# A change to a kernel

A Trainium2 kernel in Tile. Each change is traced through the code before it is run; then its result is given, and at the end why.

## The inputs

From the reference program:

~~~python
D_MODEL = 2048
BATCH = 1
SEQ = 512
DEPTH = 1
D_MIX = D_MODEL
WIDTH_A = D_MIX // 2
WIDTH_B = D_MIX - WIDTH_A
CHUNK = 128
HEADS_A = 8
DH_A = WIDTH_A // HEADS_A
HEADS_B = 16
DH_B = WIDTH_B // HEADS_B
Q_BLOCK = 128
EPS = 1e-6
SPLIT_SIZES = (WIDTH_A, WIDTH_A, WIDTH_A, WIDTH_B, WIDTH_B, WIDTH_B, WIDTH_B, HEADS_B)
D_IN = sum(SPLIT_SIZES)
kernel_name = "hybrid_gmlp_forgetting_attn_block"
_drawn_inputs = setup_inputs
def setup_inputs(seed: int = 0) -> dict:
    key = jax.random.key(seed)
    ks = jax.random.split(key, 16)
    f32 = jnp.float32
    nrm = lambda k, shape: jax.random.normal(k, shape, dtype=f32)
    row_scale = (1.0 / jnp.sqrt(jnp.arange(1, CHUNK + 1, dtype=f32)))[None, None, :, None]
    b_f = jnp.linspace(1.0, 5.0, HEADS_B, dtype=f32)[None, :] + 0.1 * nrm(ks[11], (DEPTH, HEADS_B))
    return {
        "x": nrm(ks[0], (BATCH, SEQ, D_MODEL)),
        "c": nrm(ks[1], (BATCH, D_MODEL)),
        "norm_g": 1.0 + 0.1 * nrm(ks[2], (DEPTH, D_MODEL)),
        "w_ada": nrm(ks[3], (DEPTH, D_MODEL, 3 * D_MODEL)) * D_MODEL ** -0.5,
        "b_ada": 0.01 * nrm(ks[4], (DEPTH, 3 * D_MODEL)),
        "w_in": nrm(ks[5], (DEPTH, D_MODEL, D_IN)) * D_MODEL ** -0.5,
        "ln_v_g": 1.0 + 0.1 * nrm(ks[6], (DEPTH, WIDTH_A)),
        "ln_v_b": 0.01 * nrm(ks[7], (DEPTH, WIDTH_A)),
        "w_s": nrm(ks[8], (DEPTH, HEADS_A, CHUNK, CHUNK)) * row_scale,
        "b_s": 1.0 + 0.1 * nrm(ks[9], (DEPTH, HEADS_A, CHUNK)),
        "b_f": b_f,
        "w_out": nrm(ks[10], (DEPTH, D_MIX, D_MODEL)) * D_MIX ** -0.5,
        "final_g": 1.0 + 0.1 * nrm(ks[12], (D_MODEL,)),
    }
def setup_inputs(seed=0):
    import zlib
    import numpy as np
    out = dict(_drawn_inputs(seed))
    spreads = {}
    factors = {'b_ada': 4.974, 'ln_v_b': 8.0}
    for name, (base, spread) in spreads.items():
        noise = np.random.default_rng([zlib.crc32(name.encode()), seed]).standard_normal(out[name].shape)
        drawn = base * np.exp(spread * noise) if base else spread * noise
        out[name] = __import__('jax').numpy.asarray(drawn.astype(out[name].dtype))
    for name, factor in factors.items():
        out[name] = (out[name] * factor).astype(out[name].dtype)
    return out
~~~

## The kernel

This version passes the check below. Lines that stand in the diff are not repeated here, as marked.

~~~python
from contextlib import ExitStack
import concourse.bass as bass
import concourse.tile as tile
from concourse import mybir
from concourse.masks import make_identity
from concourse._compat import with_exitstack
F32 = mybir.dt.float32
F32R = mybir.dt.float32r
BF16 = mybir.dt.bfloat16
AF = mybir.ActivationFunctionType
ALU = mybir.AluOpType
AX = mybir.AxisListType
P = 128
S = 512
D = 2048
KB = D // P
NT = S // P
EPS = 1e-6
NEG = -1.0e30
U0, V0, G0, Q0, K0, VB0, GB0, F0 = 0, 1024, 2048, 3072, 4096, 5120, 6144, 7168
@with_exitstack
def trunk_kernel(
    ctx: ExitStack,
    tc: tile.TileContext,
    x: bass.AP,
    c: bass.AP,
    norm_g: bass.AP,
    w_ada: bass.AP,
    b_ada: bass.AP,
    w_in: bass.AP,
    ln_g: bass.AP,
    ln_b: bass.AP,
    w_s: bass.AP,
    b_s: bass.AP,
    b_f: bass.AP,
    w_out: bass.AP,
    final_g: bass.AP,
    out: bass.AP,
):
    nc = tc.nc
    ada_r = w_ada[0].rearrange("(kb p) (s n) -> p kb s n", p=P, s=3)
    win_r = w_in[0].rearrange("(kb p) n -> p kb n", p=P)
    wout_r = w_out[0].rearrange("(kb p) n -> p kb n", p=P)
    const = ctx.enter_context(tc.tile_pool(name="const", bufs=1))
    act = ctx.enter_context(tc.tile_pool(name="act", bufs=KB))
    wp = ctx.enter_context(tc.tile_pool(name="wp", bufs=2))
    gp_ = ctx.enter_context(tc.tile_pool(name="gp", bufs=1))
    ps = ctx.enter_context(tc.tile_pool(name="ps", bufs=4, space=bass.MemoryType.PSUM))
    def bank(tag, name):
        return ps.tile([P, 512], F32, tag=tag, name=name)
    def split(hi, lo, src):
        nc.scalar.activation(hi, src, AF.Copy)
# ... lines 53 to 65 stand in the diff
    nhalf = const.tile([P, 1], F32, name="nhalf")
    nc.vector.memset(nhalf, -0.5)
    def rsqrt_of(dst, src, mult):
        nc.vector.tensor_scalar(dst, src, mult, EPS, ALU.mult, ALU.add)
        nc.gpsimd.tensor_tensor(dst, dst, nhalf[:, 0:1], ALU.pow)
# ... lines 71 to 89 stand in the diff
            for j in range(nk):
                k = k0 + j
                nc.tensor.matmul(pt, hi[:, j, cs], hh[k], start=(k == first), stop=False)
                nc.tensor.matmul(pt, hi[:, j, cs], hl[k], start=False, stop=False)
                nc.tensor.matmul(pt, lo[:, j, cs], hh[k], start=False, stop=(k == last))
    def mm_toks(banks, w, hi, lo, ah, al, ks, first, last):
        for t in range(NT):
            tsl = slice(t * P, (t + 1) * P)
            for j, k in enumerate(ks):
                o = banks[t][:, 0:w]
                nc.tensor.matmul(o, ah[k][:, tsl], hi[:, j, :], start=(k == first), stop=False)
                nc.tensor.matmul(o, al[k][:, tsl], hi[:, j, :], start=False, stop=False)
                nc.tensor.matmul(o, ah[k][:, tsl], lo[:, j, :], start=False, stop=(k == last))
    def col_group(segs, evs, name):
        nb = sum(w for _, w in segs) // P
        banks = [bank("mm", f"{name}_{b}") for b in range(nb)]
        nk = 8 // nb
# ... lines 107 to 114 stand in the diff
    nc.sync.dma_start(rows[0:16, :], c[0].rearrange("(a b) -> a b", b=P))
    nc.sync.dma_start(rows[16:32, :], norm_g[0].rearrange("(a b) -> a b", b=P))
    nc.sync.dma_start(rows[32:64, :], b_ada[0, 0 : 2 * D].rearrange("(a b) -> a b", b=P))
    nc.sync.dma_start(rows[64:72, :], ln_g[0].rearrange("(a b) -> a b", b=P))
    nc.sync.dma_start(rows[72:80, :], ln_b[0].rearrange("(a b) -> a b", b=P))
    xt = []
    for t in range(NT):
        xx = st.tile([P, D], F32, tag=f"x{t}", name=f"x{t}")
        nc.sync.dma_start(xx, x[0, t * P : (t + 1) * P, :])
        xt.append(xx)
    cols_p = bank("x", "cols_p")
    nc.tensor.transpose(cols_p[:, 0:80], rows, ident[0:80, 0:80])
    cols = const.tile([P, 80], F32, name="cols")
    nc.vector.tensor_copy(cols, cols_p[:, 0:80])
    cT, ngT, bshT, bscT, lngb = (cols[:, 16 * i : 16 * (i + 1)] for i in range(5))
    sc = const.tile([P, KB], F32, name="sc")
    nc.scalar.activation(sc, cT, AF.Exp, scale=-1.0)
    nc.vector.tensor_scalar(sc, sc, 1.0, None, ALU.add)
    nc.vector.reciprocal(sc, sc)
    nc.vector.tensor_tensor(sc, sc, cT, ALU.mult)
    b1 = const.tile([P, KB], F32, name="b1")
    nc.vector.tensor_scalar(b1, bscT, 1.0, None, ALU.add)
    gs = const.tile([P, KB], F32, name="gs")
    sh = const.tile([P, KB], F32, name="sh")
    accs = {}
    def ada_step(q, k0, nk, i):
        w = nk * P
        per = 512 // w
        if i == 0:
            accs[q] = st.tile([P, 2, 512], F32, name=f"acc{q}", tag="acc", bufs=2)
        a = accs[q][:, :, 0:w]
        ga = st.tile([P, per, 2, w], F32, tag="ada", name=f"ada{q}_{i}", bufs=4)
        for s in range(2):
            nc.sync.dma_start(
                ga[:, :, s, :], ada_r[:, i * per : (i + 1) * per, s, k0 * P : k0 * P + w]
            )
        for j in range(per):
            kk = i * per + j
            if kk == 0:
                nc.vector.tensor_scalar(a, ga[:, j], sc[:, 0:1], None, ALU.mult)
            else:
                nc.vector.scalar_tensor_tensor(
                    a, ga[:, j], sc[:, kk : kk + 1], a, ALU.mult, ALU.add
                )
    def ada_steps(q, k0, nk):
        return [lambda i=i: ada_step(q, k0, nk, i) for i in range(KB * nk // 4)]
    xT = []
    def make_h(q, k0, nk):
        mp = bank("x", f"mod{q}")
        for s in range(2):
            for j in range(nk):
                nc.tensor.matmul(
                    mp[:, s * nk + j : s * nk + j + 1], accs[q][:, s, j * P : (j + 1) * P],
                    ones[:, 0:1], start=True, stop=True,
                )
        ks = slice(k0, k0 + nk)
        nc.vector.tensor_tensor(sh[:, ks], mp[:, 0:nk], bshT[:, ks], ALU.add)
        nc.vector.tensor_tensor(gs[:, ks], mp[:, nk : 2 * nk], b1[:, ks], ALU.add)
        nc.vector.tensor_tensor(gs[:, ks], gs[:, ks], ngT[:, ks], ALU.mult)
        for k in range(k0, k0 + nk):
            hh[k] = act.tile([P, S], F32R, tag="hh", name=f"hh{k}")
            hl[k] = act.tile([P, S], F32R, tag="hl", name=f"hl{k}")
            nc.scalar.activation(
                hh[k], xT[k], AF.Identity, bias=sh[:, k : k + 1], scale=gs[:, k : k + 1]
            )
            nc.scalar.activation(
                xT[k], xT[k], AF.Identity, bias=sh[:, k : k + 1], scale=gs[:, k : k + 1]
            )
            nc.vector.tensor_tensor(hl[k], xT[k], hh[k].bitcast(F32), ALU.subtract)
    CH = [(0, 2), (2, 2), (4, 4), (8, 4), (12, 4)]
    for f in ada_steps(0, *CH[0]):
        f()
    ssq = st.tile([P, NT], F32, name="ssq")
    rstd = st.tile([P, NT], F32, name="rstd")
    for t in range(NT):
        junk = st.tile([P, D], BF16, name=f"junk{t}", tag="junk")
        nc.scalar.activation(junk, xt[t], AF.Square, accum_out=ssq[:, t : t + 1])
        rsqrt_of(rstd[:, t : t + 1], ssq[:, t : t + 1], 1.0 / D)
        nc.scalar.activation(xt[t], xt[t], AF.Copy, scale=rstd[:, t : t + 1])
    for kb in range(KB):
        tp = bank("mm" if kb % 2 else "x", f"xTp{kb}")
        for t in range(NT):
            nc.tensor.transpose(
                tp[:, t * P : (t + 1) * P], xt[t][:, kb * P : (kb + 1) * P], ident
            )
        xk = act.tile([P, S], F32, tag="y", name=f"xT{kb}")
        nc.scalar.activation(xk, tp, AF.Copy)
        xT.append(xk)
    make_h(0, *CH[0])
    SETS = [
        [([(U0, 512)], [0, 1, 2, 3]), ([(U0 + 512, 384)], [4, 5, 6])],
        [([(U0 + 896, 128), (G0, 384)], [7, 8, 9, 10]), ([(G0 + 384, 384)], [11, 12, 13])],
    ]
    spt = [st.tile([P, 4, 512], F32, tag=f"x{i}", name=f"sp{i}") for i in range(4)]
    sp = [spt[b // 4][:, b % 4, :] for b in range(14)]
    spilled = [False] * 14
    cur = {}
    held = None
    first = {}
    NQ = len(CH)
# ... lines 215 to 228 stand in the diff
        nw = 2 * nk
        per = -(-len(adas) // max(1, nw - 2))
        for si, sid in enumerate(order):
            grp = SETS[sid]
            if held != sid:
                cur[sid] = [
                    [bank("mm" if len(bl) == 4 else "x", f"s{q}_{b}") for b in bl] for _, bl in grp
                ]
                first[sid] = k0
                held = sid
            spill_now = si == 0 and q + 1 < NQ
# ... lines 240 to 246 stand in the diff
                    mm_cols(cur[sid][gi], hi, lo, kk, 2, first[sid], last)
            if last is None:
                continue
            for gi, (segs, bl) in enumerate(grp):
                for b, pt in zip(bl, cur[sid][gi]):
                    if not spilled[b]:
                        nc.scalar.activation(sp[b], pt, AF.Copy)
                        spilled[b] = True
                    else:
                        nc.vector.tensor_tensor(sp[b], pt, sp[b], ALU.add)
# ... lines 257 to 274 stand in the diff
    vs = pb.tile([P, NT, 4, P], F32R, name="vs")
    wsh = pb.tile([P, 8 * P], F32R, name="wsh")
    wsl = pb.tile([P, 8 * P], F32R, name="wsl")
    OFF = [0, 512, 896, 1152]
    sgb = {}
    def halves(e):
        return (slice(0, 64), slice(64, 128)) if e == 0 else (slice(64, 128), slice(0, 64))
    def evac_gb(b):
        def f(pt):
# ... lines 284 to 291 stand in the diff
    def evac_q(b):
        def f(pt):
            for e in range(2):
# ... lines 295 to 304 stand in the diff
    def evac_k(b):
        def f(pt):
            for e in range(2):
                i = 2 * (b % 2) + e
                a, o = halves(e)
                s1, s2 = KS[i]
                nc.scalar.activation(s1[a], pt[a], AF.Copy)
# ... lines 312 to 385 stand in the diff
        ft = pb.tile([P, NT, 16], F32, name="ft")
        fp = bank("x", "fp")
        for t in range(NT):
            nc.scalar.activation(ft[:, t, :], banks[t][:, 256:272], AF.Copy)
            nc.tensor.transpose(fp[0:16, t * P : (t + 1) * P], ft[:, t, :], ident)
        f1 = pb.tile([16, S], F32, name="f1", tag="p", bufs=2)
        f2 = pb.tile([16, S], F32, name="f2", tag="p", bufs=2)
        f3 = pb.tile([16, S], F32, name="f3", tag="th", bufs=2)
        f4 = pb.tile([16, S], F32, name="f4", tag="th", bufs=2)
        nc.vector.tensor_scalar(f1, fp[0:16, :], bfc[:, 0:1], None, ALU.add)
        nc.scalar.activation(f2, f1, AF.Abs)
        nc.scalar.activation(f2, f2, AF.Exp, scale=-1.0)
        nc.vector.tensor_scalar(f3, f2, 1.0, None, ALU.add)
        nc.scalar.activation(f4, f3, AF.Ln)
        nc.vector.scalar_tensor_tensor(f2, f3, -1.0, f2, ALU.add, ALU.subtract)
        nc.vector.reciprocal(f3, f3)
        nc.vector.tensor_tensor(f2, f2, f3, ALU.mult)
        nc.vector.tensor_tensor(f4, f2, f4, ALU.subtract)
        nc.vector.scalar_tensor_tensor(f4, f1, 0.0, f4, ALU.min, ALU.add)
        nc.vector.memset(f1, 1.0)
        nc.vector.tensor_tensor_scan(f3, f1, f4, 0.0, ALU.mult, ALU.add)
        split(fsplit[:, 0, :], fsplit[:, 1, :], f3)
    gate = gp_.tile([P, 4, 512], F32, name="gate")
    def gate_step(g, i):
        ga = wp.tile([P, 2, 512], F32, tag="raw", name=f"gate{g}_{i}", bufs=4)
        nc.sync.dma_start(ga, ada_r[:, 2 * i : 2 * i + 2, 2, g * 512 : (g + 1) * 512])
        for j in range(2):
            kk = 2 * i + j
            a = gate[:, g, :]
            if kk == 0:
                nc.vector.tensor_scalar(a, ga[:, j], sc[:, 0:1], None, ALU.mult)
            else:
                nc.vector.scalar_tensor_tensor(a, ga[:, j], sc[:, kk : kk + 1], a, ALU.mult, ALU.add)
    def gate_sum(g):
        gsl = slice(2 * D + g * 512, 2 * D + (g + 1) * 512)
        bg = pb.tile([P, 512], F32, name=f"bg{g}", tag="th", bufs=2)
        nc.sync.dma_start(bg, b_ada[:, gsl].broadcast_to([P, 512]))
        gp = bank("x", f"gp{g}")
        nc.tensor.matmul(gp, ones, gate[:, g, :], start=True, stop=True)
        nc.vector.tensor_tensor(gate[:, g, :], gp, bg, ALU.add)
    bias2 = gp_.tile([P, 8, P], F32, name="bias2")
    def spatial_weights():
        ws = wp.tile([P, 8, P], F32, tag="raw", name="ws", bufs=4)
        nc.sync.dma_start(ws, w_s[0].rearrange("h t s -> t h s"))
        nc.sync.dma_start(
            bias2.rearrange("p h t -> p (h t)"),
            b_s.rearrange("a h t -> a (h t)").broadcast_to([P, 8 * P]),
        )
        nc.gpsimd.affine_select(
            out=ws, in_=ws, pattern=[[0, 8], [-1, P]], compare_op=ALU.is_ge,
            fill=0.0, base=0, channel_multiplier=1,
        )
        for i in range(2):
            wt = bank("x", f"wsT{i}")
            for j in range(4):
                nc.tensor.transpose(wt[:, j * P : (j + 1) * P], ws[:, 4 * i + j, :], ident)
            sl = slice(i * 512, (i + 1) * 512)
            wt32 = pb.tile([P, 512], F32, name=f"wt32_{i}", tag="p", bufs=2)
            nc.scalar.activation(wt32, wt, AF.Copy)
            split(wsh[:, sl], wsl[:, sl], wt32)
            rp = bank("x", f"rsw{i}")
            nc.tensor.matmul(rp, ones, wt32, start=True, stop=True)
            for j in range(4):
                h = 4 * i + j
                nc.vector.scalar_tensor_tensor(
# ... lines 451 to 458 stand in the diff
            for g in range(4):
                for i in range(8):
                    fillers.append(lambda g=g, i=i: gate_step(g, i))
                fillers.append(lambda g=g: gate_sum(g))
# ... lines 463 to 491 stand in the diff
        banks = [bank("mm", f"va{g}_{t}") for t in range(NT)]
# ... lines 493 to 536 stand in the diff
        fillers.pop(0)()
    for g in range(4):
        gsl = slice(g * 512, (g + 1) * 512)
        banks = [bank("mm", f"wo{g}_{t}") for t in range(NT)]
        for ki in range(0, KB, 2):
# ... lines 542 to 547 stand in the diff
            rr = act.tile([P, S], F32, tag="y", name=f"r{g}_{t}")
            nc.vector.tensor_tensor(rr, banks[t], gate[:, g, :], ALU.mult)
            r[t][g] = rr
        for t in range(NT):
            rr = r[t][g]
            xr = pb.tile([P, 512], F32, name=f"xr{g}_{t}", tag="kstk", bufs=8)
            nc.sync.dma_start(xr, x[0, t * P : (t + 1) * P, gsl])
            nc.vector.tensor_tensor(rr, rr, xr, ALU.add)
            jk = pb.tile([P, 512], BF16, name=f"jo{g}_{t}", tag="jk", bufs=1)
            nc.scalar.activation(jk, rr, AF.Square, accum_out=ssf[:, t, g : g + 1])
            nc.vector.tensor_tensor(rr, rr, fg, ALU.mult)
    for t in range(NT):
        s1 = pb.tile([P, 1], F32, name=f"sf{t}")
        nc.vector.reduce_sum(s1, ssf[:, t, :], AX.X)
        rsqrt_of(s1, s1, 1.0 / D)
        for g in range(4):
            nc.vector.tensor_scalar(r[t][g], r[t][g], s1[:, 0:1], None, ALU.mult)
            nc.sync.dma_start(out[0, t * P : (t + 1) * P, g * 512 : (g + 1) * 512], r[t][g])
_INS = ["x", "c", "norm_g", "w_ada", "b_ada", "w_in", "ln_v_g", "ln_v_b", "w_s", "b_s", "b_f", "w_out", "final_g"]
_OUTS = [((1, 512, 2048), "float32")]
def kernel(**inputs):
    import numpy as _np
    import concourse.bacc as _bacc
    import concourse.tile as _tile
    from concourse import mybir as _mybir
    from concourse.bass_utils import run_bass_kernel_spmd as _run
    nc = _bacc.Bacc("TRN2", target_bir_lowering=False, num_devices=1, dynamic_dma_scratch_size=1024)
    arrays, args = {}, []
    for name in _INS:
        a = _np.ascontiguousarray(inputs[name])
        arrays[f"in_{name}_dram"] = a
        args.append(nc.dram_tensor(f"in_{name}_dram", a.shape, _mybir.dt.from_np(a.dtype), kind="ExternalInput").ap())
    for i, (shape, dtype) in enumerate(_OUTS):
        dt = _mybir.dt.from_np(_np.dtype(dtype))
        args.append(nc.dram_tensor(f"out_{i}_dram", shape, dt, kind="ExternalOutput").ap())
    with _tile.TileContext(nc) as tc:
        trunk_kernel(tc, *args)
    r = _run(nc, [arrays], core_ids=[0])
    return r.results[0]["out_0_dram"]
~~~

## The check

Each version is built for the chip and then run in the instruction-level simulator with its race detector on. The run must end, and the outputs must be finite and agree with the reference within bounds. A version can fail by a data race, a semaphore race, a deadlock, NaN or inf, wrong values, a read of memory that it has not written, or a refusal by the build. The simulator fills memory that was never written with NaN and refuses most reads of bytes that still belong to an earlier tile. Tile gives a tile its slot at its first write; tiles of one tag take their slots in the order in which the code first writes them, while other ready work may be reordered; a deadlock over slots is found when the kernel is built. The race detector takes semaphore waits and drains, with what follows from them, as order. Queue order serves between TensorE's matmuls and transposes, except in the row-tile case below; on another engine it does not order a compute instruction's write after an earlier compute instruction's read, whatever the distance. It also counts as data races, when nothing orders them, two engines on one PSUM bank and 32-partition quadrant, reads included; two matmuls from different row tiles of one tiling mode into one bank and quadrant; and two Pool instructions in which different Q7 cores both read or both write the same 16 partitions, the cores being counted from each operand's start partition. A wait on an engine's compute instruction covers its earlier compute instructions. Most reads of SBUF or PSUM bytes last written under another tensor's name are refused, padding included.

## Change 1, to the kernel above

~~~diff
--- before.py
+++ after.py
@@ -53,13 +53,11 @@
         nc.vector.tensor_tensor(lo, src, hi.bitcast(F32), ALU.subtract)
     ident = const.tile([P, P], F32, name="ident")
     make_identity(nc, ident)
-    ident_b = const.tile([P, P], BF16, name="ident_b")
-    nc.vector.tensor_copy(ident_b, ident)
-    mask = const.tile([P, P], BF16, name="mask")
-    nc.gpsimd.memset(mask, 0.0)
+    cmask = const.tile([P, S], F32, name="cmask")
+    nc.gpsimd.memset(cmask, 0.0)
     nc.gpsimd.affine_select(
-        out=mask, in_=mask, pattern=[[-1, P]], compare_op=ALU.is_ge,
-        fill=NEG, base=0, channel_multiplier=1,
+        out=cmask[:, S - P : S], in_=cmask[:, S - P : S], pattern=[[-1, P]],
+        compare_op=ALU.is_ge, fill=-NEG, base=0, channel_multiplier=1,
     )
     ones = const.tile([P, P], F32, name="ones")
     nc.vector.memset(ones, 1.0)
@@ -71,19 +69,27 @@
     hh = [None] * KB
     hl = [None] * KB
     fillers = []
-    def w_tile(segs, k0, nk, src=win_r, name=""):
+    slots = []
+    WPRI = 150
+    EPRI = 150
+    def w_tile(segs, k0, nk, src=win_r, name="", pri=WPRI):
         n = sum(w for _, w in segs)
-        raw = wp.tile([P, nk, n], F32, tag="raw", name=f"raw_{name}", bufs=4)
-        o = 0
-        for c0, w in segs:
-            nc.sync.dma_start(raw[:, :, o : o + w], src[:, k0 : k0 + nk, c0 : c0 + w])
-            o += w
-        hi = wp.tile([P, nk, n], F32R, tag="whi", name=f"whi_{name}")
-        lo = wp.tile([P, nk, n], F32R, tag="wlo", name=f"wlo_{name}")
-        split(hi, lo, raw)
+        with tc.high_priority(offset=pri):
+            raw = wp.tile([P, nk, n], F32, tag="raw", name=f"raw_{name}", bufs=4)
+            o = 0
+            for c0, w in segs:
+                nc.sync.dma_start(raw[:, :, o : o + w], src[:, k0 : k0 + nk, c0 : c0 + w])
+                o += w
+            hi = wp.tile([P, nk, n], F32R, tag="whi", name=f"whi_{name}")
+            lo = wp.tile([P, nk, n], F32R, tag="wlo", name=f"wlo_{name}")
+            split(hi, lo, raw)
+        return hi, lo
+    def tick():
+        if slots:
+            for f in slots.pop(0):
+                f()
         if fillers:
             fillers.pop(0)()
-        return hi, lo
     def mm_cols(banks, hi, lo, k0, nk, first, last):
         for b, pt in enumerate(banks):
             cs = slice(b * P, (b + 1) * P)
@@ -107,8 +113,10 @@
         for k in range(0, KB, nk):
             hi, lo = w_tile(segs, k, nk, name=f"{name}_{k}")
             mm_cols(banks, hi, lo, k, nk, 0, KB - 1)
-        for b in range(nb):
-            evs[b](banks[b])
+            tick()
+        with tc.high_priority(offset=EPRI):
+            for b in range(nb):
+                evs[b](banks[b])
     st_cm = tc.tile_pool(name="st", bufs=1)
     st = st_cm.__enter__()
     rows = st.tile([80, P], F32, name="rows")
@@ -215,14 +223,16 @@
     y = [None] * KB
     def silu2(dst, pt, pool, name):
         th = pool.tile([P, S], F32, name=f"th_{name}", tag="th", bufs=2)
-        nc.scalar.activation(th, pt, AF.Tanh, scale=0.5)
+        ta = nc.scalar.activation(th, pt, AF.Tanh, scale=0.5)
         nc.vector.scalar_tensor_tensor(dst, th, 1.0, pt, ALU.add, ALU.mult)
+        return ta
     def new_y(b):
         y[b] = act.tile([P, S], F32, tag="y", name=f"y{b}")
     def evac_g(b, pt, pool):
         sg = pool.tile([P, S], F32, name=f"sgA{b}", tag="sgB", bufs=3)
-        silu2(sg, pt, pool, f"a{b}")
+        ta = silu2(sg, pt, pool, f"a{b}")
         nc.vector.scalar_tensor_tensor(y[b], sg, 0.5, y[b], ALU.mult, ALU.mult)
+        return ta
     for q, (k0, nk) in enumerate(CH):
         adas = ada_steps(q + 1, *CH[q + 1]) if q + 1 < NQ else []
         order = [0, 1] if q % 2 == 0 else [1, 0]
@@ -240,7 +250,7 @@
             last = k0 + nk - 1 if (spill_now or q + 1 == NQ) else None
             for kk in range(k0, k0 + nk, 2):
                 for gi, (segs, bl) in enumerate(grp):
-                    hi, lo = w_tile(segs, kk, 2, name=f"st{q}_{sid}_{gi}_{kk}")
+                    hi, lo = w_tile(segs, kk, 2, name=f"st{q}_{sid}_{gi}_{kk}", pri=0)
                     for f in adas[:per]:
                         f()
                     adas = adas[per:]
@@ -257,18 +267,20 @@
                     if q + 1 == NQ:
                         if b < 8:
                             new_y(b)
-                            nc.scalar.activation(y[b], sp[b], AF.Gelu)
+                            last_act = nc.scalar.activation(y[b], sp[b], AF.Gelu)
                         else:
-                            evac_g(b - 8, sp[b], st)
+                            last_act = evac_g(b - 8, sp[b], st)
         if q + 1 < NQ:
             make_h(q + 1, *CH[q + 1])
     st_cm.__exit__(None, None, None)
+    with tc.issue_after(last_act.ins):
+        nc.scalar.preload_act_table_set("natural_log_exp_and_others")
     pb = ctx.enter_context(tc.tile_pool(name="pb", bufs=1))
     QS = [[pb.tile([P, S], F32R, tag="qstk", bufs=8, name=f"q{i}_{j}") for j in range(2)] for i in range(4)]
     KS = [[pb.tile([P, S], F32R, tag="kstk", bufs=8, name=f"k{i}_{j}") for j in range(2)] for i in range(4)]
     for i in range(4):
         a0 = 64 if i % 2 == 0 else 0
-        for s_, v in ((QS[i][1], -1.0), (KS[i][1], 1.0)):
+        for s_, v in ((QS[i][1], 1.0), (KS[i][1], -1.0)):
             nc.gpsimd.memset(s_.bitcast(F32), 0.0)
             nc.gpsimd.memset(s_[a0 : a0 + 6, :].bitcast(F32), v)
     fsplit = pb.tile([16, 2, S], F32R, name="fsplit")
@@ -284,8 +296,8 @@
             sg = pb.tile([P, S], F32, name=f"sgB{b}", tag="sgB", bufs=3)
             th = pb.tile([P, S], F32, name=f"thB{b}", tag="th", bufs=2)
             nc.scalar.activation(th, pt, AF.Exp, scale=-1.0)
-            nc.vector.tensor_scalar(th, th, 1.0, None, ALU.add)
-            nc.vector.reciprocal(th, th)
+            nc.scalar.activation(th, th, AF.Ln, bias=1.0)
+            nc.scalar.activation(th, th, AF.Exp, scale=-1.0)
             nc.vector.tensor_tensor(sg, th, pt, ALU.mult)
             sgb[b] = sg
         return f
@@ -295,10 +307,10 @@
                 i = 2 * (b % 2) + e
                 a, o = halves(e)
                 s1, s2 = QS[i]
-                nc.scalar.activation(s2[a], pt[a], AF.Copy, scale=0.125)
-                nc.scalar.activation(s1[a], pt[a], AF.Copy, scale=0.125)
+                nc.scalar.activation(s2[a], pt[a], AF.Copy, scale=-0.125)
+                nc.scalar.activation(s1[a], pt[a], AF.Copy, scale=-0.125)
                 nc.vector.scalar_tensor_tensor(
-                    s1[o], pt[a], 0.125, s2[a].bitcast(F32), ALU.mult, ALU.subtract
+                    s1[o], pt[a], -0.125, s2[a].bitcast(F32), ALU.mult, ALU.subtract
                 )
                 nc.gpsimd.memset(s2[o.start : o.start + 2, :].bitcast(F32), 0.0)
         return f
@@ -312,74 +324,100 @@
                 nc.scalar.activation(s1[o], pt[a], AF.Copy)
                 nc.vector.tensor_tensor(s2[a], pt[a], s1[a].bitcast(F32), ALU.subtract)
         return f
-    def score_pair(u, p):
-        nm = pb.tile([P, 8], F32, name=f"nm{u}_{p}", tag="nm", bufs=2)
-        rs = pb.tile([P, 8], F32, name=f"rs{u}_{p}", tag="rs", bufs=2)
-        for e in range(2):
-            i = 2 * p + e
+    def attention_slots(u):
+        nms, rss, lts = {}, {}, {}
+        ptt = {}
+        def score_head(i):
+            p, e = divmod(i, 2)
+            if e == 0:
+                nms[p] = pb.tile([P, 8], F32, name=f"nm{u}_{p}", tag="nm", bufs=2)
+                rss[p] = pb.tile([P, 8], F32, name=f"rs{u}_{p}", tag="rs", bufs=2)
+            nm, rs = nms[p], rss[p]
             q1, q2 = QS[i]
             k1, k2 = KS[i]
             for t in range(NT):
                 n = (t + 1) * P
                 tsl = slice(t * P, n)
-                cx = 4 * e + t
+                cx = slice(4 * e + t, 4 * e + t + 1)
                 s_ = bank("x", f"s{u}_{i}_{t}")
                 nc.tensor.matmul(s_[:, 0:n], q1[:, tsl], k1[:, 0:n], start=True, stop=False)
-                nc.tensor.matmul(s_[:, 0:n], q2[:, tsl], k2[:, 0:n], start=False, stop=False)
-                nc.tensor.matmul(s_[:, tsl], ident_b, mask, start=False, stop=True)
-                nc.vector.reduce_max(nm[:, cx : cx + 1], s_[:, 0:n], AX.X, negate=True)
+                nc.tensor.matmul(s_[:, 0:n], q2[:, tsl], k2[:, 0:n], start=False, stop=True)
+                nc.vector.tensor_tensor_reduce(
+                    out=s_[:, 0:n], in0=s_[:, 0:n], in1=cmask[:, S - n : S], scale=1.0,
+                    scalar=3.0e38, op0=ALU.add, op1=ALU.min, accum_out=nm[:, cx],
+                )
                 jk = pb.tile([P, S], BF16, name=f"j{u}_{i}_{t}", tag="jk", bufs=1)
                 nc.scalar.activation(
-                    jk[:, 0:n], s_[:, 0:n], AF.Exp, bias=nm[:, cx : cx + 1],
-                    accum_out=rs[:, cx : cx + 1],
+                    jk[:, 0:n], s_[:, 0:n], AF.Exp, bias=nm[:, cx], scale=-1.0,
+                    accum_out=rs[:, cx],
                 )
-        nc.scalar.activation(rs, rs, AF.Ln)
-        nc.vector.tensor_tensor(nm, nm, rs, ALU.subtract)
-        lp = bank("x", f"lse{u}_{p}")
-        nc.tensor.transpose(lp[0:8, 0:P], nm, ident)
-        lt = pb.tile([8, 2, P], F32R, name=f"lt{u}_{p}", tag="lt", bufs=2)
-        split(lt[:, 0, :], lt[:, 1, :], lp[0:8, 0:P])
-        for e in range(2):
-            _, o = halves(e)
-            s2 = QS[2 * p + e][1]
-            for r_ in range(2):
-                nc.sync.dma_start(
-                    s2[o.start + r_ : o.start + r_ + 1, :].bitcast(F32),
-                    lt[4 * e : 4 * e + 4, r_, :].bitcast(F32),
+        def lse(p):
+            nm, rs = nms[p], rss[p]
+            nc.scalar.activation(rs, rs, AF.Ln)
+            nc.vector.tensor_tensor(nm, nm, rs, ALU.subtract)
+            lp = bank("x", f"lse{u}_{p}")
+            nc.tensor.transpose(lp[0:8, 0:P], nm, ident)
+            lt = pb.tile([8, 2, P], F32R, name=f"lt{u}_{p}", tag="lt", bufs=2)
+            split(lt[:, 0, :], lt[:, 1, :], lp[0:8, 0:P])
+            for e in range(2):
+                _, o = halves(e)
+                s2 = QS[2 * p + e][1]
+                for r_ in range(2):
+                    nc.sync.dma_start(
+                        s2[o.start + r_ : o.start + r_ + 1, :].bitcast(F32),
+                        lt[4 * e : 4 * e + 4, r_, :].bitcast(F32),
+                    )
+        def probs(i):
+            h = 4 * u + i
+            q1, q2 = QS[i]
+            k1, k2 = KS[i]
+            pth = pb.tile([P, 1280], F32R, name=f"pth{h}", tag="pth")
+            ptl = pb.tile([P, 1280], F32R, name=f"ptl{h}", tag="ptl")
+            ptt[i] = (pth, ptl)
+            for j in range(NT):
+                n = S - j * P
+                ssl = slice(j * P, (j + 1) * P)
+                t_ = bank("x", f"t{h}_{j}")
+                nc.tensor.matmul(t_[:, 0:n], k1[:, ssl], q1[:, j * P : S], start=True, stop=False)
+                nc.tensor.matmul(t_[:, 0:n], k2[:, ssl], q2[:, j * P : S], start=False, stop=True)
+                pr = pb.tile([P, S], F32, name=f"p{h}_{j}", tag="p", bufs=2)
+                nc.scalar.activation(pr[:, 0:n], t_[:, 0:n], AF.Exp, scale=-1.0)
+                nc.gpsimd.affine_select(
+                    out=pr[:, 0:P], in_=pr[:, 0:P], pattern=[[1, P]], compare_op=ALU.is_ge,
+                    fill=0.0, base=0, channel_multiplier=-1,
                 )
-    def value_head(u, i):
-        h = 4 * u + i
-        b = 2 * u + i // 2
-        e = i % 2
-        q1, q2 = QS[i]
-        k1, k2 = KS[i]
-        pth = pb.tile([P, 1280], F32R, name=f"pth{h}", tag="pth")
-        ptl = pb.tile([P, 1280], F32R, name=f"ptl{h}", tag="ptl")
-        for j in range(NT):
-            n = S - j * P
-            ssl = slice(j * P, (j + 1) * P)
-            t_ = bank("x", f"t{h}_{j}")
-            nc.tensor.matmul(t_[:, 0:n], k1[:, ssl], q1[:, j * P : S], start=True, stop=False)
-            nc.tensor.matmul(t_[:, 0:n], k2[:, ssl], q2[:, j * P : S], start=False, stop=False)
-            nc.tensor.matmul(t_[:, 0:P], mask, ident_b, start=False, stop=True)
-            pr = pb.tile([P, S], F32, name=f"p{h}_{j}", tag="p", bufs=2)
-            nc.scalar.activation(pr[:, 0:n], t_[:, 0:n], AF.Exp)
-            osl = slice(OFF[j], OFF[j] + n)
-            split(pth[:, osl], ptl[:, osl], pr[:, 0:n])
-        op = bank("x", f"o{h}")
-        for buf in (pth, ptl):
-            for j in range(NT):
-                nc.tensor.matmul(
-                    op[:, j * P : S], vs[:, j, i, :], buf[:, OFF[j] : OFF[j] + S - j * P],
-                    start=(buf is pth and j == 0), stop=(buf is ptl and j == NT - 1),
-                )
-        a, o = halves(e)
-        if e == 0:
-            new_y(8 + b)
-        tm = pb.tile([P, S], F32, name=f"tm{h}", tag="th", bufs=2)
-        nc.scalar.activation(tm[a], op[o], AF.Copy)
-        nc.vector.tensor_tensor(tm[a], op[a], tm[a], ALU.add)
-        nc.vector.tensor_tensor(y[8 + b][a], tm[a], sgb[b][a], ALU.mult)
+                osl = slice(OFF[j], OFF[j] + n)
+                split(pth[:, osl], ptl[:, osl], pr[:, 0:n])
+        def values(i):
+            h = 4 * u + i
+            b = 2 * u + i // 2
+            e = i % 2
+            pth, ptl = ptt[i]
+            op = bank("x", f"o{h}")
+            for buf in (pth, ptl):
+                for j in range(NT):
+                    nc.tensor.matmul(
+                        op[:, j * P : S], vs[:, j, i, :], buf[:, OFF[j] : OFF[j] + S - j * P],
+                        start=(buf is pth and j == 0), stop=(buf is ptl and j == NT - 1),
+                    )
+            a, o = halves(e)
+            if e == 0:
+                new_y(8 + b)
+            tm = pb.tile([P, S], F32, name=f"tm{h}", tag="th", bufs=2)
+            nc.scalar.activation(tm[a], op[o], AF.Copy)
+            nc.vector.tensor_tensor(tm[a], op[a], tm[a], ALU.add)
+            nc.vector.tensor_tensor(y[8 + b][a], tm[a], sgb[b][a], ALU.mult)
+        c_ = lambda f, *a: (lambda: f(*a))
+        return [
+            [c_(score_head, 0), c_(score_head, 1)],
+            [c_(lse, 0), c_(score_head, 2)],
+            [c_(score_head, 3)],
+            [c_(lse, 1), c_(probs, 0)],
+            [c_(values, 0), c_(probs, 1)],
+            [c_(values, 1), c_(probs, 2)],
+            [c_(values, 2), c_(probs, 3)],
+            [c_(values, 3)],
+        ]
     def forget(banks):
         bfc = pb.tile([16, 1], F32, name="bfc")
         nc.sync.dma_start(bfc, b_f.rearrange("a h -> h a"))
@@ -451,8 +489,27 @@
                     bias2[:, h, :], rp[:, j * P : (j + 1) * P], lngb[:, 8 + h : 9 + h],
                     bias2[:, h, :], ALU.mult, ALU.add,
                 )
+    def v_group(u):
+        c0 = u * 256
+        banks = [bank("mm", f"vb{u}_{t}") for t in range(NT)]
+        segs, nk = ([(VB0 + c0, 256)], 4) if u else ([(VB0, 256), (F0, 16)], 2)
+        w = sum(z for _, z in segs)
+        for k in range(0, KB, nk):
+            hi, lo = w_tile(segs, k, nk, name=f"vb{u}_{k}")
+            mm_toks(banks, w, hi, lo, hh, hl, list(range(k, k + nk)), 0, KB - 1)
+            tick()
+        with tc.high_priority(offset=EPRI):
+            for t in range(NT):
+                src = banks[t][:, 0:256].rearrange("p (i d) -> p i d", d=64)
+                for e in range(2):
+                    a, o = halves(e)
+                    split(vs[:, t, e::2, a], vs[:, t, e::2, o], src[:, e::2, :])
+        if u == 0:
+            forget(banks)
     for u in range(4):
         c0 = u * 256
+        if u == 0:
+            v_group(0)
         if u == 1:
             fillers.append(spatial_weights)
         if u == 2:
@@ -463,29 +520,15 @@
         col_group([(GB0 + c0, 256)], [evac_gb(2 * u), evac_gb(2 * u + 1)], f"gb{u}")
         col_group([(Q0 + c0, 256)], [evac_q(2 * u), evac_q(2 * u + 1)], f"q{u}")
         col_group([(K0 + c0, 256)], [evac_k(2 * u), evac_k(2 * u + 1)], f"k{u}")
-        banks = [bank("mm", f"vb{u}_{t}") for t in range(NT)]
-        segs, nk = ([(VB0 + c0, 256)], 4) if u else ([(VB0, 256), (F0, 16)], 2)
-        w = sum(z for _, z in segs)
-        for k in range(0, KB, nk):
-            hi, lo = w_tile(segs, k, nk, name=f"vb{u}_{k}")
-            mm_toks(banks, w, hi, lo, hh, hl, list(range(k, k + nk)), 0, KB - 1)
-        for t in range(NT):
-            src = banks[t][:, 0:256].rearrange("p (i d) -> p i d", d=64)
-            for e in range(2):
-                a, o = halves(e)
-                split(vs[:, t, e::2, a], vs[:, t, e::2, o], src[:, e::2, :])
-        if u == 0:
-            forget(banks)
         for i in range(4):
             a0 = 64 if i % 2 == 0 else 0
             h = 4 * u + i
             fs = fsplit[h : h + 1, :, :].bitcast(F32)
             nc.sync.dma_start(QS[i][1][a0 + 2 : a0 + 4, :].bitcast(F32), fs)
             nc.sync.dma_start(KS[i][1][a0 + 4 : a0 + 6, :].bitcast(F32), fs)
-        score_pair(u, 0)
-        score_pair(u, 1)
-        for i in range(4):
-            value_head(u, i)
+        if u:
+            v_group(u)
+        slots.extend(attention_slots(u))
     va = [[pb.tile([P, 512], F32, tag="qstk", bufs=8, name=f"va{t}_{g}") for g in range(2)] for t in range(NT)]
     vst = [pb.tile([P, 2, 6], F32, name=f"vst{t}") for t in range(NT)]
     for g in range(2):
@@ -493,44 +536,68 @@
         for k in range(0, KB, 2):
             hi, lo = w_tile([(V0 + g * 512, 512)], k, 2, name=f"va{g}_{k}")
             mm_toks(banks, 512, hi, lo, hh, hl, [k, k + 1], 0, KB - 1)
+            tick()
         for t in range(NT):
             nc.scalar.activation(va[t][g], banks[t], AF.Gelu)
             nc.vector.bn_stats(vst[t][:, g, :], va[t][g])
+    mvs, rvs = [], []
     for t in range(NT):
         mv = pb.tile([P, 2], F32, name=f"mv{t}")
         nc.vector.bn_aggr(mv, vst[t].rearrange("p a b -> p (a b)"))
         rs_ = pb.tile([P, 1], F32, name=f"rsv{t}")
         rsqrt_of(rs_, mv[:, 1:2], 1.0)
-        for g in range(2):
+        mvs.append(mv)
+        rvs.append(rs_)
+    vhl = {}
+    def norm_half(g):
+        for t in range(NT):
             v = va[t][g]
-            nc.vector.tensor_scalar(v, v, mv[:, 0:1], rs_[:, 0:1], ALU.subtract, ALU.mult)
+            nc.vector.tensor_scalar(v, v, mvs[t][:, 0:1], rvs[t][:, 0:1], ALU.subtract, ALU.mult)
             vh = pb.tile([P, 512], F32R, name=f"vh{t}_{g}", tag="kstk", bufs=8)
             vl = pb.tile([P, 512], F32R, name=f"vl{t}_{g}", tag="kstk", bufs=8)
             split(vh, vl, v)
-            mx = bank("x", f"mix{t}_{g}")
-            for j in range(4):
-                h = 4 * g + j
-                hs = slice(h * P, (h + 1) * P)
-                js = slice(j * P, (j + 1) * P)
-                nc.tensor.matmul(mx[:, js], vh[:, js], wsh[:, hs], start=True, stop=False)
-                nc.tensor.matmul(mx[:, js], vh[:, js], wsl[:, hs], start=False, stop=False)
-                nc.tensor.matmul(mx[:, js], vl[:, js], wsh[:, hs], start=False, stop=True)
-            mt = pb.tile([P, 512], F32, name=f"mt{t}_{g}", tag="p", bufs=2)
-            for j in range(4):
-                h = 4 * g + j
-                js = slice(j * P, (j + 1) * P)
-                nc.vector.scalar_tensor_tensor(
-                    mt[:, js], mx[:, js], lngb[:, h : h + 1], bias2[:, h, :], ALU.mult, ALU.add
-                )
-                yb = y[h][:, t * P : (t + 1) * P]
-                nc.vector.tensor_tensor(yb, yb, mt[:, js], ALU.mult)
-    col_group([(G0 + 768, 256)], [lambda pt: evac_g(6, pt, pb), lambda pt: evac_g(7, pt, pb)], "ga")
-    KO = list(range(8, 16)) + list(range(8))
+            vhl[t, g] = (vh, vl)
+    def mix_head(h):
+        g, j = divmod(h, 4)
+        hs = slice(h * P, (h + 1) * P)
+        js = slice(j * P, (j + 1) * P)
+        mx = bank("x", f"mix{h}")
+        for t in range(NT):
+            vh, vl = vhl[t, g]
+            o = mx[:, t * P : (t + 1) * P]
+            nc.tensor.matmul(o, vh[:, js], wsh[:, hs], start=True, stop=False)
+            nc.tensor.matmul(o, vh[:, js], wsl[:, hs], start=False, stop=False)
+            nc.tensor.matmul(o, vl[:, js], wsh[:, hs], start=False, stop=True)
+        mt = pb.tile([P, 512], F32, name=f"mt{h}", tag="p", bufs=2)
+        b2 = bias2[:, h, :]
+        nc.vector.scalar_tensor_tensor(
+            mt.rearrange("p (n t) -> p n t", n=NT), mx.rearrange("p (n t) -> p n t", n=NT),
+            lngb[:, h : h + 1],
+            bass.AP(tensor=b2.tensor, offset=b2.offset, ap=[b2.ap[0], [0, NT], b2.ap[1]]),
+            ALU.mult, ALU.add,
+        )
+        nc.vector.tensor_tensor(y[h], y[h], mt, ALU.mult)
     yh, yl = [None] * KB, [None] * KB
-    for k in KO:
+    def split_y(k):
         yh[k] = act.tile([P, S], F32R, tag="hh", name=f"yh{k}")
         yl[k] = act.tile([P, S], F32R, tag="hl", name=f"yl{k}")
         split(yh[k], yl[k], y[k])
+    norm_half(0)
+    c_ = lambda f, *a: (lambda: f(*a))
+    slots.extend([
+        [],
+        [c_(mix_head, 0), c_(mix_head, 1)],
+        [c_(mix_head, 2), c_(mix_head, 3)],
+        [c_(norm_half, 1)],
+        [c_(split_y, 0), c_(split_y, 1)],
+        [c_(mix_head, 4), c_(mix_head, 5), c_(split_y, 2), c_(split_y, 3)],
+        [c_(mix_head, 6), c_(mix_head, 7), c_(split_y, 4), c_(split_y, 5)],
+        [c_(split_y, 6), c_(split_y, 7)],
+    ])
+    col_group([(G0 + 768, 256)], [lambda pt: evac_g(6, pt, pb), lambda pt: evac_g(7, pt, pb)], "ga")
+    KO = list(range(8, 16)) + list(range(8))
+    for k in KO[:8]:
+        split_y(k)
     ssf = pb.tile([P, NT, 4], F32, name="ssf")
     r = [[None] * 4 for _ in range(NT)]
     while fillers:
@@ -542,6 +609,7 @@
             k = KO[ki]
             hi, lo = w_tile([(g * 512, 512)], k, 2, src=wout_r, name=f"wo{g}_{k}")
             mm_toks(banks, 512, hi, lo, yh, yl, [k, k + 1], KO[0], KO[-1])
+            tick()
         fg = pb.tile([P, 512], F32, name=f"fg{g}", tag="qstk", bufs=8)
         nc.sync.dma_start(fg, final_g[gsl].rearrange("(a n) -> a n", a=1).broadcast_to([P, 512]))
         for t in range(NT):
~~~

### Trace

1. Hunks, in order.
 - `ident_b` and `mask` (BF16 [P,128]) go; `cmask` (F32 [P,512]) comes into `const`.
 - `w_tile` gains a priority offset, and `tick` pops `slots` and `fillers`.
 - `col_group` ticks after each weight step; its evacuations get priority.
 - `silu2` and `evac_g` return the activation; `pri=0` for staging; an activation table preload.
 - The constants in QS/KS swap sign. `evac_gb` uses Exp, Ln, Exp. `evac_q` scales by -0.125.
 - Attention is split into 8 slots (tags nm, rs, jk, lt, pth, ptl, p, th, x, y).
 - `v_group` moves first for u=0. `norm_half`, `mix_head` and `split_y` become slots (tags kstk, p, x, hh, hl). The output loop ticks.

2. Signs. Does the negated score still give the softmax? Q data is scaled by -0.125. K rows 0..3 of the aux block hold -1 and Q rows 4..5 hold +1, so the bank holds -(qk + Fq - Fk) - lse_row. The lse rows are zeroed by `nc.gpsimd.memset(s2[o.start : o.start + 2, :]...)` before the scores. The min of the negated score is -max, so `AF.Exp, bias=nm, scale=-1.0` is exp(s-max). After `lse`, the row holds -max-ln(rs) and its coefficient is -1, so exp(-t) is the probability. The signs agree.

3. Mask. For t=0, n=128, `cmask[:, S - n : S]` is the diagonal block; for t=3 it is all 512 columns, the diagonal last. `affine_select` keeps 0 where p-col >= 0 and fills +1e30 elsewhere. `tensor_tensor_reduce` has one PSUM input and one SBUF input, and an fp32 PSUM output, which the Trainium skill's page on PSUM allows for VectorE.

4. In `probs` the diagonal block is now masked after Exp. Can Exp overflow? Masked entries carry Fq-Fk > 0 over up to 127 tokens. With b_f near 1 the mean log-forget is about 0.45, giving about 57; an unlucky head could pass 88. `nc.gpsimd.affine_select(out=pr[:, 0:P]...fill=0.0)` replaces those entries before `split`. This stays a modest risk that depends on the draw.

5. Slot timing. `col_group` with 256 columns has nb=2, nk=4, so 4 ticks. The attention of u drains in the gb (4) and q (4) groups of u+1. `evac_q`, which overwrites QS, is traced after the eighth. `evac_k` and `v_group(u+1)` come later still. For u=3 the 8 ticks of va g=0 drain all, before `va[0][0]` takes a qstk slot.

6. sgB has 3 slots. At the gb evacuation of u+1, sgB{2u} and sgB{2u+1} are still to be read by `values`. sgB{2u+2} takes the third slot; sgB{2u+3} must await `values(0)` and `values(1)`. Does that cycle? thB{2u+3} holds one of two th slots, leaving one for the tm tiles. Two mm banks remain for the q group, and the x banks are separate. `values(0)` and `values(1)` depend on none of the waiting work, so the slot comes free.

7. pth and ptl have one buffer: slot 4 lists `values(0)` before `probs(1)`, and so on to the last. nm and rs have all 8 columns written by two `score_head` calls before each `lse`.

8. Mixing. `norm_half(0)` uses 8 kstk tiles. `mix_head` 0..3 fill slots 1 and 2, and `norm_half(1)` in slot 3 needs their release: ordered. The ga group takes 4 ticks; slots 4..7 run in the output loop at ki=0,2,4,6, and k=0 is first needed at ki=8. split_y(6) and split_y(7) land at ki=6, after `mix_head` 6 and 7. y[6] is multiplied by gate and mix in swapped order, which commutes.

9. Fillers: 1 + 36 entries. From u=2 there are 16+16+16 ticks, and `while fillers` closes any remainder. The `bass.AP` for bias2 repeats 128 columns with step 0 as a source, partition dim first; mt and mx are split as 4×128, matching.

10. Space. The staging pool has been closed before `pb`, so the peak is const+act+wp+gp+pb. In bytes per partition, small tiles padded to 32:
 - const: 512+2048+512+32+320+4*64 = 3680.
 - act: 3 tags * 16 * 2048 = 98304.
 - wp: raw 4*4096, whi 2*4096, wlo 2*4096 = 32768.
 - gp: 8192+4096 = 12288.
 - pb: qstk 16384, kstk 16384, fsplit 4096, vs 8192, wsh 4096, wsl 4096, sgB 6144, th 4096, nm and rs 128, jk 1024, lt 2048, pth 5120, ptl 5120, p 4096, bfc 32, ft 256, vst 256, mv 128, rsv 128, ssf 64, sf 128 = 82016.
 Sum: 229056.

11. Limit. The Trainium skill's page on SBUF gives 224 KiB active, 229376 bytes, less the DMA descriptor scratch. The kernel sets `dynamic_dma_scratch_size=1024`, so if that is bytes per partition, 228352 remain. The new total is over by 704. Before, ident_b and mask took 512 where cmask takes 2048, so the old total was 227520, which fits by 832. Could the padding decide it? Unpadded, the small tiles save 28+28+64+96+112+112 = 440, giving 228616, still over by 264. Does any removed tile pay the difference? Every pb tag keeps its size and count, so no.

12. Open point: whether the scratch of 1024 counts per partition. The default carve-out named is 16 KiB per partition, which fits that reading. Were no scratch taken, 320 bytes would remain and the kernel would fit.

13. Weighing. The order, the signs and the slots close. The certain-on-every-schedule candidate is the space sum, which is met at build, before the possible overflow of step 4. The forecast is a refusal for lack of SBUF, with the scratch accounting as the main doubt.

Verdict before the run: the build refuses it (chance of passing: 36 in 100).

### Result

The version was refused by the build.

~~~text
ValueError: Not enough space for pool "pb" with 80.09375 kb per partition, max_allocated=0 in MemoryType.SB. There was 79.25 kb per partition left
  Pool allocated at kernel.py:278
  line 652, in kernel: trunk_kernel(tc, *args)
~~~

## Why change 1 failed

Another version passed the same check. Against the failing version:

~~~diff
--- before.py
+++ after.py
@@ -53,11 +53,17 @@
         nc.vector.tensor_tensor(lo, src, hi.bitcast(F32), ALU.subtract)
     ident = const.tile([P, P], F32, name="ident")
     make_identity(nc, ident)
-    cmask = const.tile([P, S], F32, name="cmask")
+    cmask = const.tile([P, S], BF16, name="cmask")
+    cmaskT = const.tile([P, P], BF16, name="cmaskT")
     nc.gpsimd.memset(cmask, 0.0)
+    nc.gpsimd.memset(cmaskT, 0.0)
     nc.gpsimd.affine_select(
         out=cmask[:, S - P : S], in_=cmask[:, S - P : S], pattern=[[-1, P]],
         compare_op=ALU.is_ge, fill=-NEG, base=0, channel_multiplier=1,
+    )
+    nc.gpsimd.affine_select(
+        out=cmaskT, in_=cmaskT, pattern=[[1, P]], compare_op=ALU.is_ge,
+        fill=-NEG, base=0, channel_multiplier=-1,
     )
     ones = const.tile([P, P], F32, name="ones")
     nc.vector.memset(ones, 1.0)
@@ -346,9 +352,8 @@
                     out=s_[:, 0:n], in0=s_[:, 0:n], in1=cmask[:, S - n : S], scale=1.0,
                     scalar=3.0e38, op0=ALU.add, op1=ALU.min, accum_out=nm[:, cx],
                 )
-                jk = pb.tile([P, S], BF16, name=f"j{u}_{i}_{t}", tag="jk", bufs=1)
                 nc.scalar.activation(
-                    jk[:, 0:n], s_[:, 0:n], AF.Exp, bias=nm[:, cx], scale=-1.0,
+                    s_[:, 0:n], s_[:, 0:n], AF.Exp, bias=nm[:, cx], scale=-1.0,
                     accum_out=rs[:, cx],
                 )
         def lse(p):
@@ -380,12 +385,9 @@
                 t_ = bank("x", f"t{h}_{j}")
                 nc.tensor.matmul(t_[:, 0:n], k1[:, ssl], q1[:, j * P : S], start=True, stop=False)
                 nc.tensor.matmul(t_[:, 0:n], k2[:, ssl], q2[:, j * P : S], start=False, stop=True)
+                nc.vector.tensor_tensor(t_[:, 0:P], t_[:, 0:P], cmaskT, ALU.add)
                 pr = pb.tile([P, S], F32, name=f"p{h}_{j}", tag="p", bufs=2)
                 nc.scalar.activation(pr[:, 0:n], t_[:, 0:n], AF.Exp, scale=-1.0)
-                nc.gpsimd.affine_select(
-                    out=pr[:, 0:P], in_=pr[:, 0:P], pattern=[[1, P]], compare_op=ALU.is_ge,
-                    fill=0.0, base=0, channel_multiplier=-1,
-                )
                 osl = slice(OFF[j], OFF[j] + n)
                 split(pth[:, osl], ptl[:, osl], pr[:, 0:n])
         def values(i):
@@ -621,7 +623,7 @@
             xr = pb.tile([P, 512], F32, name=f"xr{g}_{t}", tag="kstk", bufs=8)
             nc.sync.dma_start(xr, x[0, t * P : (t + 1) * P, gsl])
             nc.vector.tensor_tensor(rr, rr, xr, ALU.add)
-            jk = pb.tile([P, 512], BF16, name=f"jo{g}_{t}", tag="jk", bufs=1)
+            jk = pb.tile([P, 512], F32, name=f"jo{g}_{t}", tag="p", bufs=2)
             nc.scalar.activation(jk, rr, AF.Square, accum_out=ssf[:, t, g : g + 1])
             nc.vector.tensor_tensor(rr, rr, fg, ALU.mult)
     for t in range(NT):
~~~

The message reports arithmetic at pool allocation. `pb` wants 80.09375 KiB, or 82016 bytes; 79.25 KiB, or 81152 bytes, is left. The shortfall is 864 bytes.

The change does not enlarge `pb`; it shrinks what is left. `ident_b` and `mask` (two BF16 tiles of 256 bytes per partition) leave `const`, and `cmask = const.tile([P, S], F32, name="cmask")` takes 2048, a growth of 1536. By the message's figures the passing kernel had 81152 + 1536 = 82688 bytes for the same `pb`, 672 spare, and those spare bytes protected it.

In the repair, `cmask` in BF16 (1024) plus `cmaskT` (256) give back 768, which alone leaves 96 missing. Dropping both uses of tag `jk` gives back 1024: the score Exp writes into `s_` and the output square uses tag `p`, whose slots already hold 2048 bytes. Together 1792 are freed, so 928 are spare by count. That cures the shortage.

The deciding rule, that a pool must fit in what the other open pools leave of a partition, is in the message; the SBUF page's size table gives the capacity, 224 KiB active per partition less the descriptor scratch.

On a chip. The build refuses this version, so no program exists and nothing reaches a chip.

The trace in hindsight. Steps 10 and 11 decided it, by the real cause: the sum of 82016 for `pb` equals the message's 80.09375 KiB exactly.

Four figures in step 11 are false: "228352 remain" should be 228192 (147040 for the other pools plus 81152 left), "over by 704" should be 864, "fits by 832" should be 672, and the unpadded "still over by 264" should be 424. The missing 160 bytes are in no printed line.

Step 12's doubt is settled in effect: 1184 bytes per partition are withheld beyond the printed tiles (229376 less 228192), which agrees with a scratch of 1024 per partition plus the 160. If the 160 are no part of the scratch, step 12's "320 bytes would remain" should be 160. The rate in step 4 is an estimate; the overflow it raises was not run here, and the passing version adds `cmaskT` before the Exp, so it does not carry that risk.

To carry over. When a mask or other constant tile is widened or changed from BF16 to F32 in a kernel whose SBUF pools nearly fill a partition, add up every open pool in bytes, counting the tiles removed against the tiles added, and allow for the descriptor scratch and for some further bytes (160 here) reserved outside the printed tiles.
